# A change to a kernel

A Trainium2 kernel in raw Bass. Each change is traced through the code before it is run; then its result is given, and at the end why.

## The inputs

From the reference program:

~~~python
D_MODEL = 1024
BATCH = 1
SEQ = 128
DEPTH = 2
DEC_BATCH = 1
DEC_SEQ = 256
PAST_LEN = 128
GRID_W = 64
N_EVEN = (DEPTH + 1) // 2
N_ODD = DEPTH // 2
CHUNK = 128
Q_BLOCK = 128
RET_HEADS = 4
RET_DK = 128
RET_DV = 128
ML_HEADS = 4
ML_DK = 128
ML_DV = 128
GQA_HEADS = 8
GQA_KV_HEADS = 2
GQA_HD = 64
DIFF_HEADS = 4
DIFF_DH = 64
ROPE_THETA = 10000.0
PEER_HEADS = 8
N_KEYS = 128
N_EXPERTS = N_KEYS * N_KEYS
PK_DIM = 256
PK_TOPK = 16
PEER_BLOCK = 128
N_MOD = 6
ALPHA = (2 * DEPTH) ** 0.25
BETA = (8 * DEPTH) ** -0.25
LN_EPS = 1e-5
RMS_EPS = 1e-6
EVEN_WIDTHS = (RET_HEADS * RET_DK, RET_HEADS * RET_DK, RET_HEADS * RET_DV, RET_HEADS * RET_DV,
               ML_HEADS * ML_DK, ML_HEADS * ML_DK, ML_HEADS * ML_DV, ML_HEADS * ML_DV, 4 * ML_HEADS)
EVEN_IN = sum(EVEN_WIDTHS)
EVEN_MIX = RET_HEADS * RET_DV + ML_HEADS * ML_DV
ODD_IN = sum(ODD_WIDTHS)
ODD_MIX = GQA_HEADS * GQA_HD + DIFF_HEADS * 2 * DIFF_DH
~~~

The reference program's inputs, by name, type and shape:

~~~text
x_prompt: float32 [1, 128, 1024]
x_sample: float32 [1, 256, 1024]
state_ret: float32 [1, 1, 2, 4, 128, 128]
state_mlstm_C: float32 [1, 1, 2, 4, 128, 128]
state_mlstm_n: float32 [1, 1, 2, 4, 128]
state_mlstm_m: float32 [1, 1, 2, 4]
cache_gqa_k: float32 [1, 1, 128, 2, 64]
cache_gqa_v: float32 [1, 1, 128, 2, 64]
cache_diff_k: float32 [1, 1, 128, 4, 2, 64]
cache_diff_v: float32 [1, 1, 128, 4, 128]
c: float32 [1, 1024]
c_ctx: float32 [1024]
ada_w: float32 [2, 1024, 6144]
ada_b: float32 [2, 6144]
ln_g: float32 [2, 2, 1024]
ln_b: float32 [2, 2, 1024]
even_w_in: float32 [1, 1024, 4112]
even_b_gate: float32 [1, 16]
ret_decay_logit: float32 [1, 2, 4]
ret_gn_g: float32 [1, 512]
ml_gn_g: float32 [1, 512]
even_w_out: float32 [1, 1024, 1024]
odd_w_in: float32 [1, 1024, 2304]
q_norm_g: float32 [1, 64]
k_norm_g: float32 [1, 64]
diff_lambda: float32 [1, 4, 64]
diff_subln_g: float32 [1, 128]
odd_w_out: float32 [1, 1024, 1024]
peer_w_q: float32 [2, 1024, 2048]
peer_sub_keys: float32 [2, 2, 128, 128]
peer_u: float32 [2, 16384, 1024]
peer_v: float32 [2, 16384, 1024]
~~~

## The kernel

This version passes the check below. Parts that the changes do not touch are left out, as marked.

~~~python
from contextlib import ExitStack
import math
import numpy as np
import concourse.bass as bass
from concourse import mybir
from concourse.alu_op_type import AluOpType as ALU
F32 = mybir.dt.float32
F32R = mybir.dt.float32r
BF16 = mybir.dt.bfloat16
F16 = mybir.dt.float16
U32 = mybir.dt.uint32
ACT = mybir.ActivationFunctionType
AX = mybir.AxisListType.X
P = 128
D = 1024
KB = D // P
TT = 3
T = TT * P
DEPTH = 2
N_MOD = 6
H = 4
HW = H * P
GQ_HEADS, KV_HEADS, HD = 8, 2, 64
# ... lines 24 to 27 left out
CH = 512
EVEN_CH = 256
JC = 4
ADA_CH = N_MOD * D // CH
# ... lines 32 to 40 left out
C_IDENT, C_IOTA, C_KEEPF, C_KEEPB, C_RELF, C_RELB = (P * n for n in range(6))
# ... lines 42 to 46 left out
class Steps:
    def __init__(self, eng, sem):
        self.eng, self.sem, self.n = eng, sem, 0
    def mark(self, ins):
        self.n += 1
        ins.then_inc(self.sem, 1)
    def wait(self):
        self.eng.wait_ge(self.sem, self.n)
    def seq(self, ins):
        self.mark(ins)
        self.wait()
def build(nc, I, O):
# ... lines 59 to 76 left out
    with top:
        X = sb(top, "X", [P, TT, D])
        CST = sb(top, "CST", [P, C_ALL])
        MOD = sb(top, "MOD", [P, DEPTH, N_MOD * KB, 2])
        CT = sb(top, "cond_t", [P, KB, 2])
        CTZ = sb(top, "cond_slots", [P, KB, 14])
        B = sb(top, "ada_b_t", [P, DEPTH * N_MOD * KB])
        GATE = sb(top, "GATE", [P, 2, D])
        LNC = sb(top, "ln_cols", [P, 2, DEPTH * 2, KB])
        FOLD = sb(top, "ln_fold", [P, 2, KB, 2])
        ROOM = -(-nc.sbuf_base // 32) * 32
        WD = nc.dram_tensor("spread_gates", [P, T // TG, N_KEYS, TG], F32).ap()
        ident = CST[:, C_IDENT:C_IDENT + P]
        iota = CST[:, C_IOTA:C_IOTA + P]
        FIRST = 2 * ADA_CH // N_MOD * 2
        HALF_COLS = CH // 2
        def ada_half(l, m):
            n, hf = divmod(m, 2)
            return I["ada_w"][l * ADA_CH + n][:, :, HALF_COLS * hf:HALF_COLS * hf + HALF_COLS]
        def mod_half(pe, PR, AW, m, used):
            for kk in range(2):
                for i in range(4):
# ... lines 99 to 109 stand in the diff
            to = PM[:, part * 16:part * 16 + 16].rearrange("p (q c j) -> p c q j", q=4, c=2)
            for c in range(2):
                mm = pe.matmul(to[:, c], ROW[:, row, c * P:(c + 1) * P], PICK[:, 0:8], start=True, stop=True)
            mm.then_inc(turned, 1)
        def mod_add(dve, v, l, PM, a, b):
            c = slice(a * KB, b * KB)
            v.seq(dve.tensor_tensor(MOD[:, l, c, :], PM[:, 2 * a * KB:2 * b * KB].rearrange("p (c j) -> p c j", j=2),
                                    B[:, (l * N_MOD + a) * KB:(l * N_MOD + b) * KB].unsqueeze(2).broadcast_to([P, (b - a) * KB, 2]), ALU.add))
            for part in (1, 4):
                if a <= part < b:
                    m = MOD[:, l, part * KB:(part + 1) * KB, :]
                    v.seq(dve.tensor_scalar_add(m, m, 1.0))
# ... lines 122 to 124 left out
        def spread(row, n):
            return row.broadcast_to([P, n])
        def even_project(first_ada, HT, HH, HL, W, w_in, QKT, RV, RG, MVA, MO, LI, FF, RT, rows):
            DT, QD, KD, CD = RT
            LF, BB, CR, NM, EM, MM, ONE, SM, M0, COL, MC, WIN, WOLD = (rows[n] for n in (
                "log_f", "b_sum", "c_rows", "m_rows", "exp_m_rows", "run_max", "ones", "m_ends", "m0", "cols", "m_cols", "w_in", "w_old"))
            KINDS = ((0, 0), (0, 1), (1, 0), (2, 1))
            UNITS = [(t, d) for t in range(TT) for d in range(2)]
            with ExitStack() as st:
                SLOTS, PARTS, NCH = len(w_in), 2, 8 * HW // EVEN_CH
                HALVES = HW // EVEN_CH
                NT = 4 * HALVES
                PER = EVEN_CH // P
                WH, WL = (sb(st, n, [P, PARTS, KB, EVEN_CH], F32R) for n in ("even_w_hi", "even_w_lo"))
# ... lines 139 to 143 left out
                SG = sb(st, "sigmoid", [P, 2, EVEN_CH])
                REST = 2 * ADA_CH - FIRST
                GATE_AT = 6
                AW = sb(st, "ada_w_ring", [P, 2, KB, HALF_COLS])
                RING = 4
                A0 = nc.alloc_sbuf_tensor_at(unique("ada_w_first"), [P, RING, KB, HALF_COLS], F32, offset=first_ada)[:, :, :, :]
                E = sb(st, "cond_e", [P, KB, 2])
                LNR = sb(st, "ln_in_rows", [2 * DEPTH * 2 * KB, P])
                ROW = sb(st, "mod_rows", [P, 2, HALF_COLS])
                PICK = sb(st, "mod_pick", [P, 32])
                COLS = sb(st, "gate_cols", [P, KB, 2, P])
                PR = ps(st, "mod_row_ps", [P, 2, CH])
                PM = ps(st, "mod_ps", [P, N_MOD * KB * 2])
# ... lines 157 to 162 stand in the diff
                    sem(st, n) for n in ("small_in", "ident_in", "ada_b_in", "x_in", "consts_in", "ln_in", "ln_turned", "exp_cond",
                                         "cond_ready", "ada_first_used", "first_row", "first_turned"))
                (lnc_done, gates_taken, rows_zeroed, m_in, ln_done, m_ready, em_ready, cols_done, small_done, cols_ready, small_ready,
                 win_sub) = (sem(st, n) for n in (
                    "ln_cols_done", "gates_taken", "rows_zeroed", "m_in", "ln_done", "m_ready", "em_ready", "cols_done", "small_done",
                    "cols_ready", "small_ready", "win_sub"))
                slots_made = sem(st, "cond_slots_made")
                xt_done, xt_taken, mod_made, ht_made, h_split = (
                    sem(st, n) for n in ("x_turned", "x_taken", "first_mod_made", "ht_made", "h_split"))
                aw_used, row_ready, turned, rows_zero, pick_made, gate_mod, cols_made, gate_rows, gate_taken = (
                    sem(st, n) for n in ("ada_w_used", "row_ready", "turned", "rows_zero", "pick_made", "gate_mod", "gate_cols_made",
                                         "gate_rows", "gate_taken"))
                w_hi, w_lo = sem(st, "w_hi_ready"), sem(st, "w_lo_ready")
                gate_in, item_done, item_taken, zeroed, gates_done, logit_in, a_step, v_step, lg_ready, ex_done, sig_done, rg_in, ones_done = (
                    sem(st, n) for n in ("gate_in", "item_done", "item_taken", "zeroed", "gates_done",
                                         "logit_in", "a_step", "v_step", "lg_ready", "ex_done", "sig_done", "rg_in", "ones_done"))
                block = st.enter_context(nc.Block())
                def items(n):
                    return PER * n if n < NT else PER * NT + TT * (n - NT)
# ... lines 182 to 196 stand in the diff
                            sp.wait_ge(aw_used, n - 1)
                        sp.dma_start(AW[:, n % 2], ada_half(0, FIRST + n)).then_inc(aw_in[n % 2], 16)
                        if n + SLOTS < NCH:
                            sp.wait_ge(w_lo, n + 1)
                            sp.dma_start(W[:, n % SLOTS], I["even_w"][n + SLOTS]).then_inc(w_in[n % SLOTS], 16)
                @block.gpsimd
                def _(pool):
                    pool.memset(GW[:, :, :], 0.0).then_inc(zeroed, 1)
                    pool.memset(GB[:, :], 0.0).then_inc(zeroed, 1)
                    pool.memset(MVA[:, :, :, P:P + 1], 1.0).then_inc(ones_done, 1)
                    pool.wait_ge(zeroed, 2)
                    pool.wait_ge(first_used, FIRST - 1)
                    for kind, at in enumerate((0, 64, 32, 96)):
# ... lines 210 to 221 left out
                    pool.wait_ge(gate_mod, 1)
                    pool.tensor_copy(COLS[:, :, :, :], MOD[:, 0, 2 * KB:3 * KB, :].unsqueeze(3).broadcast_to([P, KB, 2, P])).then_inc(cols_made, 1)
                @block.tensor
                def _(pe):
                    def turn_x(kb):
                        if kb >= 4:
                            pe.wait_ge(xt_taken, kb - 3)
                        for t in range(TT):
                            mm = pe.transpose(PJ[:, kb % 4, t * P:(t + 1) * P], X[:, t, kb * P:(kb + 1) * P], ident)
# ... lines 231 to 271 stand in the diff
                                        mm = pe.matmul(PJ[:, item % 4, 0:T], w[:, k, i * P:(i + 1) * P], h[:, k, :], **at)
                                    else:
                                        mm = pe.matmul(PJ[:, item % 4, 0:EVEN_CH], h[:, k, i * P:(i + 1) * P], w[:, k, :], **at)
                            mm.then_inc(item_done, 1)
                        pe.wait_ge(aw_in[n % 2], 16 * (n // 2 + 1))
                        g, q = divmod(n, 4)
                        if n == 0:
                            pe.wait_ge(slots_made, 1)
                        if q == 0 and g >= 2:
                            pe.wait_ge(row_ready, g - 1)
                        for k in range(KB):
                            i = 32 * (k % 4)
                            mm = pe.matmul(PR[i:i + 8, g % 2, 0:HALF_COLS], cond_slot(k, q), AW[:, n % 2, k, :],
                                           start=(q == 0 and k < 4), stop=(q == 3 and k >= 4))
                        mm.then_inc(aw_used, 1)
                        if g and q == 0:
                            pe.wait_ge(row_ready, g)
                            if g == 2:
# ... lines 290 to 296 stand in the diff
                            mm.then_inc(gates_done, 1)
                        if n == 4:
                            pe.wait_ge(gates_taken, 2)
                            pe.wait_ge(m_ready, 1)
                            pe.wait_ge(em_ready, 1)
                            for i, rows_ in enumerate((CR, EM)):
                                for t in range(TT):
                                    mm = pe.transpose(PG[:, (i * TT + t) * R:(i * TT + t + 1) * R], rows_[:, t * P:(t + 1) * P],
                                                      CST[0:R, C_IDENT:C_IDENT + R])
                            for i in range(2 * H):
                                mm = pe.matmul(PG[:, 6 * R + i * 6:6 * R + (i + 1) * 6], CST[0:R, C_SEL + i * P:C_SEL + (i + 1) * P],
                                               SM[:, :, :].rearrange("p t j -> p (t j)"), start=True, stop=True)
                            mm.then_inc(small_done, 1)
                        if GATE_AT <= n < GATE_AT + 4:
                            c, half = divmod(n - GATE_AT, 2)
# ... lines 312 to 315 left out
                            for kb in range(4):
                                mm = pe.matmul(PG[:, kb * P:(kb + 1) * P], COLS[:, 4 * half + kb, c, :], ident, start=True, stop=True)
                            mm.then_inc(gate_rows, 1)
                    pe.wait_ge(row_ready, REST // 4)
                    part_columns(pe, PM, ROW, PICK, (REST // 4 - 1) % 2, N_MOD - 1, turned)
                @block.scalar
                def _(act):
                    def high_part(n):
                        act.wait_ge(w_in[n % SLOTS], 16 * (n // SLOTS + 1))
                        if n >= PARTS:
                            act.wait_ge(item_done, items(n - PARTS + 1))
                        act.activation(WH[:, n % PARTS], W[:, n % SLOTS], ACT.Copy).then_inc(w_hi, 1)
                    a = Steps(act, a_step)
                    act.dma_start(CST[:, 0:P], I["consts"][:, 0:P]).then_inc(ident_in, 16)
                    act.dma_start(B[:, :], I["ada_b_t"]).then_inc(bias_in, 16)
                    act.wait_ge(small_in, 16)
                    act.activation(E[:, :, :], CT[:, :, :], ACT.Exp, scale=-1.0).then_inc(e_done, 1)
# ... lines 333 to 352 stand in the diff
                    a.seq(act.activation(TMP[:, :], LG[:, 0, :], ACT.Abs))
                    a.seq(act.activation(TMP[:, :], TMP[:, :], ACT.Exp, scale=-1.0))
                    a.seq(act.activation(TMP[:, :], TMP[:, :], ACT.Ln, bias=1.0))
                    act.wait_ge(lg_ready, 2)
                    for n in range(2 * H):
                        lg, nlg, lg128 = LG[:, 1, n:n + 1], LG[:, 2, n:n + 1], LG[:, 3, n:n + 1]
                        rel = CST[:, C_RELF:C_RELF + P] if n < H else CST[:, C_RELB:C_RELB + P]
                        act.activation(EX[:, n, :], rel, ACT.Exp, scale=lg)
                        act.activation(QD[:, n, :], iota, ACT.Exp, scale=lg if n < H else nlg, bias=lg if n < H else lg128)
                        act.activation(KD[:, n:n + 1], CST[:, C_IDX + (n < H):C_IDX + (n < H) + 1], ACT.Exp, scale=lg)
                    act.activation(CD[:, :], LG[:, 3, :], ACT.Exp).then_inc(ex_done, 1)
                    for n in range(NCH):
                        if 2 <= n + 1 < NCH:
                            high_part(n + 1)
                        for i in range(items(n + 1) - items(n)):
                            item = items(n) + i
                            act.wait_ge(item_done, item + 1)
                            if n < NT:
                                act.activation(QKT[:, item, :], PJ[:, item % 4, 0:T], ACT.Copy,
                                               scale=P ** -0.5 if item // 4 % 2 else 1.0).then_inc(item_taken, 1)
                                continue
                            what, half = divmod(n - NT, HALVES)
                            t = i
                            src, at = PJ[:, item % 4, 0:EVEN_CH], slice(half * EVEN_CH, (half + 1) * EVEN_CH)
                            heads = slice(half * PER, (half + 1) * PER)
                            if what == 0:
                                act.activation(RV[:, t, heads, :], src.rearrange("p (h e) -> p h e", h=PER), ACT.Copy).then_inc(item_taken, 1)
                            elif what == 1:
                                g = half * TT + t
                                act.activation(RG[:, t, at], src, ACT.Copy).then_inc(rg_in, 1)
                                if g >= 2:
                                    act.wait_ge(sig_done, g - 1)
                                act.activation(SG[:, g % 2, :], src, ACT.Sigmoid).then_inc(item_taken, 1)
                            elif what == 2:
                                act.activation(MVA[:, t, heads, 0:P], src.rearrange("p (h e) -> p h e", h=PER), ACT.Copy).then_inc(item_taken, 1)
                            else:
                                act.activation(MO[:, t, at], src, ACT.Sigmoid).then_inc(item_taken, 1)
                        if n % 4 == 3:
                            g = n // 4
                            act.wait_ge(aw_used, n + 1)
                            if g >= 2:
                                act.wait_ge(turned, g - 1)
                            act.activation(ROW[:, g % 2, :], PR[:, g % 2, 0:HALF_COLS], ACT.Copy).then_inc(row_ready, 1)
                        if n == 0:
                            act.wait_ge(gates_done, 1)
                            act.activation(LI[:, :], PG[0:64, 0:T], ACT.Identity, bias=GB[0:64, :]).then_inc(gates_taken, 1)
                            act.activation(FF[:, :], PG[64:P, 0:T], ACT.Identity, bias=GB[64:P, :]).then_inc(gates_taken, 1)
# ... lines 400 to 402 left out
                            act.activation(LF[:, :], LF[:, :], ACT.Ln, bias=1.0).then_inc(ln_done, 1)
                        if n == 3:
                            act.wait_ge(m_ready, 1)
                            act.activation(EM[:, :], NM[:, :], ACT.Exp, scale=-1.0).then_inc(em_ready, 1)
# ... lines 407 to 410 left out
                        if GATE_AT <= n < GATE_AT + 4:
                            c, half = divmod(n - GATE_AT, 2)
                            act.wait_ge(gate_rows, n - GATE_AT + 1)
                            act.activation(GATE[:, c, half * CH:(half + 1) * CH], PG[:, :], ACT.Copy).then_inc(gate_taken, 1)
                @block.vector
                def _(dve):
                    def low_part(n):
                        dve.wait_ge(w_hi, n + 1)
                        dve.tensor_tensor(WL[:, n % PARTS], W[:, n % SLOTS], WH[:, n % PARTS].bitcast(F32), ALU.subtract).then_inc(w_lo, 1)
# ... lines 420 to 430 left out
                    def run_maxima():
                        dve.wait_ge(m_in, 32)
                        for t, d in ((0, 0), (0, 1), (1, 0), (2, 1), (2, 0), (1, 1)):
                            r = slice(32 * d, 32 * d + H)
                            last = lambda x, t: x[r, t * P + (0 if d else P - 1):t * P + (1 if d else P)]
                            if t:
                                first = (t == 1) == (d == 0)
                                before = 3 - t
                                v.seq(dve.tensor_copy(SM[r, t, 1:2], M0[r, :]) if first else
                                      dve.tensor_tensor(SM[r, t, 1:2], last(BB, before), last(MM, before), ALU.add))
# ... lines 441 to 443 left out
                        dve.tensor_tensor(NM[:, :], BB[:, :], MM[:, :], ALU.add).then_inc(m_ready, 1)
                    def take_columns():
                        dve.wait_ge(small_done, 1)
                        dve.tensor_copy(COL[:, :, :, :], PG[:, 0:6 * R].rearrange("p (n t r) -> p n t r", n=2, t=TT)).then_inc(cols_ready, 1)
                        dve.tensor_copy(MC[:, :, :, :], PG[:, 6 * R:6 * R + 48].rearrange("p (n t j) -> p n t j", n=2 * H, t=TT)).then_inc(small_ready, 1)
                        dve.wait_ge(cols_ready, 1)
                        dve.wait_ge(small_ready, 1)
                        for j, (t, d) in enumerate(KINDS[2:]):
                            m = MC[:, d * H:(d + 1) * H, t, :]
                            dve.tensor_tensor(WOLD[:, j, :], m[:, :, 1], m[:, :, 0], ALU.subtract).then_inc(win_sub, 1)
                        for n, (t, d) in enumerate(KINDS):
                            dve.tensor_tensor(WIN[:, n, :], COL[:, 0, t, 32 * d:32 * d + H], MC[:, d * H:(d + 1) * H, t, 0],
                                              ALU.subtract).then_inc(win_sub, 1)
                    v = Steps(dve, v_step)
                    for n in range(2):
                        dve.memset(PR[:, n, :], 0.0).then_inc(rows_zero, 1)
                    dve.wait_ge(e_done, 1)
                    v.seq(dve.tensor_scalar_add(E[:, :, :], E[:, :, :], 1.0))
                    v.seq(dve.reciprocal(E[:, :, :], E[:, :, :]))
                    dve.tensor_tensor(CT[:, :, :], CT[:, :, :], E[:, :, :], ALU.mult).then_inc(cond_ready, 1)
                    v.seq(dve.memset(CTZ[:, :, :], 0.0))
                    dve.wait_ge(cond_ready, 1)
                    dve.tensor_copy(CTZ[:, :, 6:8], CT[:, :, :]).then_inc(slots_made, 1)
                    dve.wait_ge(ident_in, 16)
                    dve.tensor_reduce(PICK[:, :], ident.rearrange("p (j c) -> p c j", j=4), AX, ALU.add).then_inc(pick_made, 1)
# ... lines 469 to 486 stand in the diff
                    dve.tensor_scalar_mul(LG[:, 3, :], LG[:, 1, :], float(P)).then_inc(lg_ready, 1)
                    dve.wait_ge(ex_done, 1)
                    for n in range(2 * H):
                        keep = CST[:, C_KEEPF:C_KEEPF + P] if n < H else CST[:, C_KEEPB:C_KEEPB + P]
                        v.mark(dve.tensor_tensor(EX[:, n, :], EX[:, n, :], keep, ALU.mult))
                    v.wait()
                    v.seq(dve.tensor_tensor(DT[:, :, :], EX[:, 0:H, :], EX[:, H:2 * H, :], ALU.add))
                    for n in range(NCH):
                        if 2 <= n + 1 < NCH:
                            low_part(n + 1)
                        what, half = divmod(n - NT, HALVES)
                        for t in range(TT if what == 1 else 0):
                            g = half * TT + t
                            dve.wait_ge(rg_in, g + 1)
                            dve.wait_ge(item_taken, items(n) + t + 1)
# ... lines 502 to 509 left out
                        if n == 5:
                            dve.wait_ge(turned, 1)
                            mod_add(dve, v, 0, PM, 2, 3)
                            dve.sem_inc(gate_mod, 1)
                    dve.wait_ge(sig_done, HALVES * TT)
                    dve.wait_ge(turned, REST // 4)
                    mod_add(dve, v, 0, PM, 3, N_MOD)
        def retention(QKT, RV, MIX, RT):
            DT, QD, KD, CD = RT
            with ExitStack() as st:
                S0 = sb(st, "state0", [P, 2, H, P])
                SU = sb(st, "state1", [P, 2, H, P])
                NS = sb(st, "prompt_state", [P, 2, H, P])
                AT = sb(st, "att_t", [P, 2, TT, P])
                QF = sb(st, "q_decayed", [P, 2, 2, 2, P])
                KR = sb(st, "k_decayed", [P, 2, 4, P])
                PA = ps(st, "att_ps", [P, 2, CH])
                PK = ps(st, "k_rows_ps", [P, 2, CH])
                PS = ps(st, "state_ps", [P, 2, CH])
                PO = ps(st, "out_ps", [P, 2, CH])
# ... lines 530 to 577 left out
                def _(act):
                    def rows(h):
# ... lines 580 to 582 left out
                        for n, (t, d) in enumerate(KINDS):
                            ins = act.activation(KR[:, h % 2, n, :], PK[:, h % 2, t * P:(t + 1) * P], ACT.Copy,
                                                 scale=KD[:, d * H + h:d * H + h + 1])
                        ins.then_inc(k_rows, 1)
                    rows(0)
                    rows(1)
                    for h in range(H):
                        act.wait_ge(o_done, h + 1)
                        act.activation(MIX[:, :, h, :], PO[:, h % 2, 0:T].rearrange("p (t e) -> p t e", t=TT),
                                       ACT.Copy).then_inc(o_taken, 1)
# ... lines 593 to 596 left out
                def _(dve):
                    def begin(h):
# ... lines 599 to 601 left out
                        dve.tensor_tensor(AT[:, h % 2, :, :], PA[:, h % 2, 0:T].rearrange("p (t l) -> p t l", t=TT),
                                          DT[:, h:h + 1, :].broadcast_to([P, TT, P]), ALU.mult).then_inc(att_t, 1)
                        for d in range(2):
                            ins = dve.tensor_tensor(QF[:, h % 2, d, :, :], QKT[:, h, P:T].rearrange("p (t l) -> p t l", t=2),
                                                    QD[:, d * H + h:d * H + h + 1, :].broadcast_to([P, 2, P]), ALU.mult)
                        ins.then_inc(q_dec, 1)
# ... lines 608 to 610 left out
                    for h in range(H):
                        dve.wait_ge(st_done, h + 1)
                        dve.tensor_copy(NS[:, :, h, :], PS[:, h % 2, 0:2 * P].rearrange("p (d e) -> p d e", d=2))
                        for d in range(2):
                            ins = dve.scalar_tensor_tensor(SU[:, d, h, :], S0[:, d, h, :], CD[:, d * H + h:d * H + h + 1],
                                                           PS[:, h % 2, (2 + d) * P:(3 + d) * P], ALU.mult, ALU.add)
                        ins.then_inc(st_taken, 1)
# ... lines 618 to 639 left out
        def norm_apply(act, t, S, root_in, root_out, scaled, normed):
# ... lines 641 to 643 left out
            for half in range(2):
                x = X[:, t, half * CH:(half + 1) * CH]
                act.activation(x, x, ACT.Identity, scale=S[2][:, t, 2:3], bias=S[2][:, t, 3:4]).then_inc(normed, 1)
        def turn_tile(pe, PO, t, normed, turned):
            for half in range(2):
# ... lines 649 to 652 left out
                mm.then_inc(turned, 1)
        def fold_tile(act, PO, HT, t, turned, taken):
            c = COND[t]
            act.wait_ge(turned, 2 * t + 1)
            for kb in range(4):
                ins = act.activation(HT[:, t, kb, :], PO[:, t, 0, kb * P:(kb + 1) * P], ACT.Identity,
                                     scale=FOLD[:, 0, kb, c:c + 1], bias=FOLD[:, 1, kb, c:c + 1])
            ins.then_inc(taken, 1)
        def split_tile(dve, v, PO, HT, HH, HL, t, turned, taken):
            at, c = slice(t * P, (t + 1) * P), COND[t]
            dve.wait_ge(turned, 2 * t + 2)
# ... lines 664 to 679 left out
        def out_project(MIX, MT, W, w_in, l, HH, HL, ahead, behind, RG=None):
            with ExitStack() as st:
                S = norm_tiles(st)
                HT = sb(st, "next_ht", [P, TT, KB, P])
# ... lines 684 to 774 left out
        def out_project_split(MIX, MH, W, w_at, w_in, l, HH, HL, ahead, behind):
            with ExitStack() as st:
                S = norm_tiles(st)
                at = -(-nc.sbuf_base // 32) * 32
                HT = sb(st, "next_ht", [P, TT, KB, P])
                ML = nc.alloc_sbuf_tensor_at(unique("mix_lo"), [P, TT, KB, P], F32R, offset=at)[:, :, :, :]
                WH = [nc.alloc_sbuf_tensor_at(unique("w_out_hi"), [P, 4, CH], F32R, offset=ROOM + o)[:, :, :] for o in (160256, 168448)]
                WH.append(sb(st, "w_out_hi", [P, 4, CH], F32R)[:, :, :])
                WL = nc.alloc_sbuf_tensor_at(unique("w_out_lo"), [P, 2, KB, CH], F32R, offset=w_at)[:, :, :, :]
# ... lines 784 to 791 left out
                PIECES = 2 * KB // 2
# ... lines 793 to 928 left out
        def peer_front(l, M, shared, ada):
            (HH, HL, U, UH, UL, HG, V0, W0, PH_, HD, u_in, uh, ul, h_done, g_done, v0_in, w0_in, WQ, KEY, wq_in, key_in, hg_out) = shared
            with ExitStack() as st:
# ... lines 932 to 959 left out
                R = M.at("second_gated", M.phase + 12288, [P, 3, 2, 16, P], F16)
# ... lines 961 to 975 left out
                PS = ps(early, "score_ps", [P, CH])
                if ada is not None:
                    PIECES, SLOTS = 4 * ADA_CH, 4
                    AW = M.at("ada_w_ring", M.v0, [P, SLOTS, 4, 256])
                    ROW, PICK = take["mod_rows"], take["mod_pick"]
                    PR = ps(early, "mod_row_ps", [P, 2, CH])
                    PM = ps(early, "mod_ps", [P, N_MOD * KB * 2])
                    aw_in = [sem(st, f"ada_w_in{n}") for n in range(SLOTS)]
                    aw_used, row_done, row_ready, mod_turned, rows_zero, pick_made, mod_made = (sem(st, n) for n in (
# ... lines 985 to 1151 left out
                def _(act):
# ... lines 1153 to 1167 left out
                    def high_part(n):
                        if n % JC == 0:
                            act.wait_ge(u_in[n // JC % 2], 16 * (n // (2 * JC) + 1))
                        act.activation(UH[:, n % 2, :], U[n // JC % 2][:, n % JC, :], ACT.Copy).then_inc(uh, 1)
# ... lines 1172 to 1236 left out
                def _(dve):
# ... lines 1238 to 1242 left out
                    def low_part(n):
                        dve.wait_ge(uh, n + 1)
                        dve.tensor_tensor(UL[:, n % 2, :], U[n // JC % 2][:, n % JC, :], UH[:, n % 2, :].bitcast(F32),
                                          ALU.subtract).then_inc(ul, 1)
# ... lines 1247 to 1299 left out
                    def key_sums(t, c):
                        ins = dve.tensor_reduce(GS[:, t, 1 + c, :], EQ[:, :, :], AX, ALU.add)
# ... lines 1302 to 1325 left out
                    def one_hots(h):
# ... lines 1327 to 1336 left out
                        for part, g in enumerate((G1, G2)):
                            ins = dve.tensor_tensor(pairs(R[:, h % 3, part]), pairs(R[:, h % 3, 1]), each(g), ALU.mult)
# ... lines 1339 to 1411 left out
        def peer_experts(l, M, shared, out, behind, next_h):
            (HH, HL, U, UH, UL, HG, V0, W0, PH_, HD, u_in, uh, ul, h_done, g_done, v0_in, w0_in, WQ, KEY, wq_in, key_in, hg_out) = shared
            with ExitStack() as st:
# ... lines 1415 to 1425 left out
                HT = M.at("next_ht", M.phase + 6144, [P, TT, KB, P])
                NHH, NHL = next_h if out is None else (None, None)
                V, W = (V0, V1), (W0, W1)
                PO = ps(st, "out_ps", [P, TT, 2, CH])
                v_in, w_in = (v0_in, sem(st, "v_in1")), (w0_in, sem(st, "w_in1"))
# ... lines 1431 to 1518 left out
                def _(act):
                    def high_part(n):
                        if n % JC == 0:
                            act.wait_ge(u_in[n // JC % 2], 16 * (n // (2 * JC) + 1))
                        act.activation(UH[:, n % 2, :], U[n // JC % 2][:, n % JC, :], ACT.Copy).then_inc(uh, 1)
# ... lines 1524 to 1564 left out
                def _(dve):
                    v = Steps(dve, v_step)
                    def low_part(n):
                        dve.wait_ge(uh, n + 1)
                        dve.tensor_tensor(UL[:, n % 2, :], U[n // JC % 2][:, n % JC, :], UH[:, n % 2, :].bitcast(F32),
                                          ALU.subtract).then_inc(ul, 1)
# ... lines 1571 to 1616 left out
        def peer_buffers(l):
            M = Map(ROOM, nc.sbuf_usable_end - ROOM)
# ... lines 1619 to 1621 left out
            HG = M.at("hidden_ring", 0, [P, 2, 4, T])
            HH = M.at("h_hi", 12288, [P, KB, T], F32R)
            HL = M.at("h_lo", 24576, [P, KB, T], F32R)
            U = tuple(M.at(f"u_slot{n}", M.u + 16384 * n, [P, JC, KB * P]) for n in range(2))
            WQ = M.at("peer_wq", M.wq, [P, 2, KB, 256])
            KEY = M.at("keys_t", M.wq + 16384, [P, 2, N_KEYS])
# ... lines 1628 to 1634 left out
        def peer(l, buffers, out=None, behind=(), next_h=None):
            with ExitStack() as st:
                M, HH, HL, U, HG, WQ, KEY, u_in, wq_in, key_in = buffers[:10]
# ... lines 1638 to 1642 left out
                HD = nc.dram_tensor(unique("hidden_early"), [P, EARLY // 4, 4, T], F32).ap()
# ... lines 1644 to 1650 left out
        def odd_project(HH, HL, W, w_in, Z, GS, LN, COLS, ctx):
            with ExitStack() as st:
                SLOTS, PARTS, NW = len(w_in), 2, W[0].shape[-1]
                NCH = Z.shape[-1] // NW
                QK_CH, ROPE_CH = -(-(GQ_HEADS + KV_HEADS) * HD // NW), -(-ROPE_HEADS * HD // NW)
                WH, WL = (sb(st, n, [P, PARTS, KB, NW], F32R) for n in ("odd_w_hi", "odd_w_lo"))
# ... lines 1657 to 1659 left out
                MS = sb(st, "mean_square", [P, TT, NN])
                RO = sb(st, "rotated", [P, 4, ROPE_HEADS, 32])
                PJ = ps(st, "proj_ps", [P, 4, CH])
                PG = ps(st, "gate_ps", [P, 2, 2, CH])
# ... lines 1664 to 1666 left out
                w_hi, w_lo = sem(st, "w_hi_ready"), sem(st, "w_lo_ready")
# ... lines 1668 to 1698 left out
                def _(pe):
                    for n in range(NCH):
# ... lines 1701 to 1708 left out
                        for t in range(TT):
                            item = n * TT + t
# ... lines 1711 to 1721 left out
                def _(act):
                    def high_part(n):
                        act.wait_ge(w_in[n % SLOTS], 16 * (n // SLOTS + 1))
                        if n >= PARTS:
                            act.wait_ge(done, TT * (n - PARTS + 1))
                        for a in range(0, KB, 4):
                            act.activation(WH[:, n % PARTS, a:a + 4], W[n % SLOTS][:, a:a + 4], ACT.Copy).then_inc(w_hi, 1)
                    act.dma_start(QG[:, :], spread(I["qk_norm_g"], 2 * HD)).then_inc(g_in, 16)
                    high_part(0)
                    for n in range(NCH):
                        if n + 1 < NCH:
                            high_part(n + 1)
                        for t in range(TT):
                            item = n * TT + t
# ... lines 1736 to 1745 left out
                def _(dve):
                    def low_part(n):
                        for a in range(0, KB, 4):
                            dve.wait_ge(w_hi, 2 * n + a // 4 + 1)
                            dve.tensor_tensor(WL[:, n % PARTS, a:a + 4], W[n % SLOTS][:, a:a + 4], WH[:, n % PARTS, a:a + 4].bitcast(F32),
                                              ALU.subtract).then_inc(w_lo, 1)
# ... lines 1752 to 1768 left out
                    def rotate():
                        dve.wait_ge(taken, TT * ROPE_CH)
                        for t in range(TT):
# ... lines 1772 to 1783 left out
                            for g in range(2):
                                ins = dve.tensor_copy(GS[:, t, g * HD:(g + 1) * HD], Z[:, t, 512 + (1 - g) * HD:512 + (2 - g) * HD])
# ... lines 1786 to 1800 left out
        def attend(Z, GS, MIX, ctx, ahead):
            with ExitStack() as st:
# ... lines 1803 to 1805 left out
                E = sb(st, "exp_s", [P, 2, 2, 3 * P])
                ET = sb(st, "exp_t", [P, 2, 2, 3 * P])
                MX = sb(st, "row_max", [P, 2, 2])
                SB = 4
                SU = sb(st, "row_sum", [P, SB, 2])
# ... lines 1811 to 1814 left out
                MS = sb(st, "mean_square", [P, TT, H])
                PS = ps(st, "score_ps", [P, 2, 2, CH])
                PT = ps(st, "exp_t_ps", [P, 2, CH])
                PO = ps(st, "o_ps", [P, 2, CH])
# ... lines 1819 to 1837 left out
                def _(pe):
# ... lines 1839 to 1847 left out
                    def scores(n):
# ... lines 1849 to 1852 left out
                        for c in range(2):
                            r = slice(c * HD, (c + 1) * HD)
                            kb = (0 if u // 2 == c else 1) if u < 4 else 2 + u - 4
# ... lines 1856 to 1888 left out
                def _(act):
# ... lines 1890 to 1894 left out
                    def exps(n):
# ... lines 1896 to 1902 left out
                        for c in range(2):
                            ins = act.activation(E[:, n % 2, c, 0:m], PS[:, n % 2, c, 0:m], ACT.Exp, scale=HD ** -0.5,
                                                 bias=MX[:, n % 2, c:c + 1], accum_out=SU[:, n % SB, c:c + 1])
# ... lines 1906 to 1933 left out
                def _(dve):
# ... lines 1935 to 1968 left out
                    def head_gains(t):
                        dve.wait_ge(root_out, t + 1)
                        v.seq(dve.reciprocal(MS[:, t, :], MS[:, t, :]))
                        for h in range(H):
                            m = MIX[:, t, 4 + h, :]
                            ins = dve.scalar_tensor_tensor(m, m, MS[:, t, h:h + 1], SG[:, :], ALU.mult, ALU.mult)
# ... lines 1975 to 1993 left out
        def mlstm(QKT, MVA, MO, MIX, rows, ahead):
            NM, MM, COL, MC, WIN, WOLD = (rows[n] for n in ("m_rows", "run_max", "cols", "m_cols", "w_in", "w_old"))
            with ExitStack() as st:
                C0 = sb(st, "mstate0", [P, 2, H, P + 1])
                CU = sb(st, "mstate1", [P, 2, H, P + 1])
                NC = sb(st, "prompt_mstate", [P, 2, H, P + 1])
                AM = sb(st, "att_masked", [P, 2, H, TT, P])
                EE = sb(st, "exp_w", [P, TT, 2, H, P])
                QS = sb(st, "q_scaled", [P, 2, 2, H, P])
                KW = sb(st, "k_weighed", [P, 2, 4, P])
# ... lines 2004 to 2006 left out
                PA = ps(st, "att_ps", [P, 2, CH])
                PK = ps(st, "k_ps", [P, CH])
# ... lines 2009 to 2094 left out
                def _(act):
                    def weigh_k(h):
# ... lines 2097 to 2099 left out
                        for n, (t, d) in enumerate(KINDS):
                            ins = act.activation(KW[:, h % 2, n, :], PK[:, t * P:(t + 1) * P], ACT.Copy, scale=WIN[:, n, h:h + 1])
# ... lines 2102 to 2133 left out
                def _(dve):
# ... lines 2135 to 2147 left out
                    def masks(h):
                        dve.wait_ge(att_done, h + 1)
                        for d in range(2):
                            keep = CST[:, (C_KEEPB if d else C_KEEPF):(C_KEEPB if d else C_KEEPF) + P]
                            ins = dve.tensor_tensor(AM[:, d, h, :, :], PA[:, h % 2, 0:T].rearrange("p (t l) -> p t l", t=TT),
                                                    keep.unsqueeze(1).broadcast_to([P, TT, P]), ALU.mult)
                        ins.then_inc(att_taken, 1)
                    def take_states(h):
                        dve.wait_ge(cu_done, h + 1)
                        dve.tensor_copy(NC[:, :, h, :], PC[:, 0, 0:2 * (P + 1)].rearrange("p (d e) -> p d e", d=2)).then_inc(nc_taken, 1)
                        for d in range(2):
                            ins = dve.scalar_tensor_tensor(CU[:, d, h, :], C0[:, d, h, :], WOLD[:, d, h:h + 1],
# ... lines 2160 to 2201 left out
        with ExitStack() as ev:
            ht_at = -(-nc.sbuf_base // 32) * 32
            HT = sb(ev, "HT", [P, KB, T])
            first_ada = -(-nc.sbuf_base // 32) * 32
            QKT = sb(ev, "qk_t", [P, 4 * H, T])
# ... lines 2207 to 2224 left out
            with ExitStack() as pr:
                SLOTS = 2
                HH = sb(pr, "h_hi", [P, KB, T], F32R)
                HL = sb(pr, "h_lo", [P, KB, T], F32R)
                W = sb(pr, "even_w_ring", [P, SLOTS, KB, EVEN_CH])
                w_in = [sem(pr, f"even_w_in{n}") for n in range(SLOTS)]
# ... lines 2231 to 2238 left out
            M, HH, HL, U, HG, WQ, KEY, u_in, wq_in, key_in, wq, u, key = bufs
# ... lines 2240 to 2287 left out
        at = pos[t * P:(t + 1) * P]
# ... lines 2289 to 2300 left out
    part = [w[:, n * HW:(n + 1) * HW] for n in range(8)]
# ... lines 2302 to 2348 left out
    I = {n: nc.dram_tensor(f"in_{n}", v.shape, mybir.dt.from_np(v.dtype), kind="ExternalInput").ap()
         for n, v in arrays.items()}
# ... lines 2351 to 2359 left out
~~~

## The check

Each version is built for the chip and then run in the instruction-level simulator with its race detector on. The run must end, and the outputs must be finite and agree with the reference within bounds. A version can fail by a data race, a semaphore race, a deadlock, NaN or inf, wrong values, a read of memory that it has not written, or a refusal by the build. The simulator fills memory that was never written with NaN and refuses most reads of bytes that still belong to an earlier tile.

## Change 1, to the kernel above

~~~diff
--- before.py
+++ after.py
@@ -99,11 +99,6 @@
                     mm = pe.matmul(PR[32 * i:32 * i + 2, m % 2, 0:HALF_COLS], CT[:, 4 * kk + i, :], AW[:, 4 * kk + i, :],
                                    start=(kk == 0), stop=(kk == 1))
             mm.then_inc(used, 1)
-        def mod_columns(pe, PM, ROW, PICK, m, turned):
-            for c in range(2):
-                at = (m * 2 + c) * 2
-                mm = pe.matmul(PM[:, at:at + 2], ROW[:, m % 2, c * P:(c + 1) * P], PICK[:, 0:2], start=True, stop=True)
-            mm.then_inc(turned, 1)
         def cond_slot(k, q):
             return CTZ[:, k, 6 - 2 * q:14 - 2 * q]
         def part_columns(pe, PM, ROW, PICK, row, part, turned):
@@ -157,6 +152,9 @@
                 PJ = ps(st, "proj_ps", [P, 4, CH])
                 PG = ps(st, "gates_ps", [P, CH])
                 assert REST == NCH and GATE_AT + 4 < NCH
+                PAIRED = [a + g for g in range(FIRST // 2) for a in (0, FIRST // 2)]
+                PAIRS = len(PAIRED) // 2
+                assert PER * SLOTS == 4 and KB == 2 * PAIRS
                 aw_in = [sem(st, f"ada_w_in{n}") for n in range(2)]
                 first_in = [sem(st, f"ada_first_in{n}") for n in range(RING)]
                 small_in, ident_in, bias_in, x_in, cst_in, ln_in, ln_turned, e_done, cond_ready, first_used, first_row, first_turned = (
@@ -182,15 +180,14 @@
                 @block.sync
                 def _(sp):
                     sp.dma_start(CT[:, :, :], I["cond_t"]).then_inc(small_in, 16)
-                    for m in range(FIRST):
-                        if m == RING:
-                            for t in range(TT):
-                                sp.dma_start(X[:, t, :], I["x"][t]).then_inc(x_in, 16)
-                        if m >= RING:
-                            sp.wait_ge(first_used, m - RING + 1)
-                        sp.dma_start(A0[:, m % RING], ada_half(0, m)).then_inc(first_in[m % RING], 16)
-                    for n in range(SLOTS):
-                        sp.dma_start(W[:, n], I["even_w"][n]).then_inc(w_in[n], 16)
+                    for t in range(TT):
+                        sp.dma_start(X[:, t, :], I["x"][t]).then_inc(x_in, 16)
+                    for i, m in enumerate(PAIRED):
+                        if i % 2 == 0 and i // 2 < SLOTS:
+                            sp.dma_start(W[:, i // 2], I["even_w"][i // 2]).then_inc(w_in[i // 2], 16)
+                        if i >= RING:
+                            sp.wait_ge(first_used, i - RING + 1)
+                        sp.dma_start(A0[:, i % RING], ada_half(0, m)).then_inc(first_in[i % RING], 16)
                     sp.dma_start(CST[:, P:C_ALL], I["consts"][:, P:C_ALL]).then_inc(cst_in, 16)
                     for n in range(NCH):
                         if n >= 2:
@@ -231,41 +228,59 @@
                         mm.then_inc(xt_done, 1)
                     pe.wait_ge(cond_ready, 1)
                     pe.wait_ge(rows_zero, 2)
-                    for m in range(FIRST):
-                        pe.wait_ge(first_in[m % RING], 16 * (m // RING + 1))
-                        if m >= 2:
-                            pe.wait_ge(first_row, m - 1)
-                        mod_half(pe, PR, A0[:, m % RING], m, first_used)
-                        if m:
-                            if m == 1:
-                                pe.wait_ge(pick_made, 1)
-                            pe.wait_ge(first_row, m)
-                            mod_columns(pe, PM, ROW, PICK, m - 1, first_turned)
-                        if m in (RING - 1, RING):
-                            pe.wait_ge(x_in, 16 * TT)
-                            for kb in range(4 * (m - RING + 1), 4 * (m - RING + 2)):
-                                turn_x(kb)
-                        elif 0 < m < FIRST - 1:
-                            for _ in range(5):
-                                pe.matmul(PG[:, 0:P], ident, ident, start=True, stop=True)
-                    pe.wait_ge(first_row, FIRST)
-                    mod_columns(pe, PM, ROW, PICK, FIRST - 1, first_turned)
-                    for _ in range(8):
-                        pe.matmul(PG[:, 0:P], ident, ident, start=True, stop=True)
+                    def first_mod(i):
+                        pe.wait_ge(first_in[i % RING], 16 * (i // RING + 1))
+                        if i >= 2:
+                            pe.wait_ge(first_row, i - 1)
+                        mod_half(pe, PR, A0[:, i % RING], i, first_used)
+                    def first_columns(i):
+                        pe.wait_ge(first_row, i + 1)
+                        for c in range(2):
+                            at = (PAIRED[i] * 2 + c) * 2
+                            mm = pe.matmul(PM[:, at:at + 2], ROW[:, i % 2, c * P:(c + 1) * P], PICK[:, 0:2], start=True, stop=True)
+                        mm.then_inc(first_turned, 1)
+                    def first_products(g):
+                        for item in range(PER * SLOTS):
+                            n, i = divmod(item, PER)
+                            if g == 0 and i == 0:
+                                pe.wait_ge(w_hi, n + 1)
+                                pe.wait_ge(w_lo, n + 1)
+                            for k in (2 * g, 2 * g + 1):
+                                if item == 0:
+                                    pe.wait_ge(h_split, k + 1)
+                                for part, (w, h) in enumerate(((WH, HH), (WH, HL), (WL, HH))):
+                                    mm = pe.matmul(PJ[:, item, 0:T], w[:, n, k, i * P:(i + 1) * P], h[:, k, :],
+                                                   start=(k == 0 and part == 0), stop=(k == KB - 1 and part == 2))
+                            if g == PAIRS - 1:
+                                mm.then_inc(item_done, 1)
+                    def keep_warm(n):
+                        for _ in range(n):
+                            pe.matmul(PG[:, 0:P], ident, ident, start=True, stop=True)
+                    pe.wait_ge(pick_made, 1)
+                    pe.wait_ge(x_in, 16 * TT)
+                    for kb in range(KB):
+                        turn_x(kb)
                     pe.wait_ge(ln_in, 32)
                     pe.transpose(PG[:, 0:2 * DEPTH * 2 * KB], LNR[:, :],
                                  CST[0:2 * DEPTH * 2 * KB, C_IDENT:C_IDENT + 2 * DEPTH * 2 * KB]).then_inc(ln_turned, 1)
+                    pe.wait_ge(lnc_done, 1)
+                    keep_warm(6)
+                    pe.wait_ge(xt_taken, KB)
+                    for g in range(PAIRS):
+                        first_mod(2 * g)
+                        first_mod(2 * g + 1)
+                        first_columns(2 * g)
+                        first_columns(2 * g + 1)
+                        keep_warm(4)
+                        first_products(g)
                     for n in range(NCH):
                         pe.wait_ge(w_hi, n + 1)
                         pe.wait_ge(w_lo, n + 1)
                         hi, lo = WH[:, n % PARTS], WL[:, n % PARTS]
-                        for i in range(items(n + 1) - items(n)):
+                        for i in range(items(n + 1) - items(n) if n >= SLOTS else 0):
                             item = items(n) + i
-                            if item >= 4:
-                                pe.wait_ge(item_taken, item - 3)
+                            pe.wait_ge(item_taken, item - 3)
                             for k in range(KB):
-                                if item == 0:
-                                    pe.wait_ge(h_split, k + 1)
                                 for part, (w, h) in enumerate(((hi, HH), (hi, HL), (lo, HH))):
                                     at = dict(start=(k == 0 and part == 0), stop=(k == KB - 1 and part == 2))
                                     if n < NT:
@@ -290,7 +305,6 @@
                                 pe.wait_ge(gate_mod, 1)
                             part_columns(pe, PM, ROW, PICK, (g - 1) % 2, 1 + g, turned)
                         if n == 0:
-                            pe.wait_ge(lnc_done, 1)
                             pe.wait_ge(gate_in, 8 * 16)
                             for k in range(KB):
                                 mm = pe.matmul(PG[:, 0:T], GW[:, k, :], HT[:, k, :], start=(k == 0), stop=(k == KB - 1))
@@ -333,20 +347,22 @@
                     n = DEPTH * 2 * KB
                     act.dma_start(LNR[0:n, :], I["ln_g"].rearrange("l i (k p) -> (l i k) p", p=P)).then_inc(ln_in, 16)
                     act.dma_start(LNR[n:2 * n, :], I["ln_b"].rearrange("l i (k p) -> (l i k) p", p=P)).then_inc(ln_in, 16)
-                    for m in range(FIRST):
-                        act.wait_ge(first_used, m + 1)
-                        if m >= 2:
-                            act.wait_ge(first_turned, m - 1)
-                        act.activation(ROW[:, m % 2, :], PR[:, m % 2, 0:HALF_COLS], ACT.Copy).then_inc(first_row, 1)
                     high_part(0)
-                    act.wait_ge(mod_made, 1)
-                    for kb in range(KB):
-                        act.wait_ge(xt_taken, kb + 1)
-                        for c, at in enumerate((slice(0, P), slice(P, T))):
-                            ins = act.activation(HT[:, kb, at], HT[:, kb, at], ACT.Identity, scale=MOD[:, 0, KB + kb, c:c + 1],
-                                                 bias=MOD[:, 0, kb, c:c + 1])
-                        ins.then_inc(ht_made, 1)
-                    high_part(1)
+                    for g in range(PAIRS):
+                        for i in (2 * g, 2 * g + 1):
+                            act.wait_ge(first_used, i + 1)
+                            if i >= 2:
+                                act.wait_ge(first_turned, i - 1)
+                            act.activation(ROW[:, i % 2, :], PR[:, i % 2, 0:HALF_COLS], ACT.Copy).then_inc(first_row, 1)
+                        act.wait_ge(mod_made, g + 1)
+                        for kb in (2 * g, 2 * g + 1):
+                            act.wait_ge(xt_taken, kb + 1)
+                            for c, at in enumerate((slice(0, P), slice(P, T))):
+                                ins = act.activation(HT[:, kb, at], HT[:, kb, at], ACT.Identity, scale=MOD[:, 0, KB + kb, c:c + 1],
+                                                     bias=MOD[:, 0, kb, c:c + 1])
+                            ins.then_inc(ht_made, 1)
+                        if g == 0:
+                            high_part(1)
                     act.dma_start(LG[:, 0, :], spread(I["ret_logit"], 2 * H)).then_inc(logit_in, 16)
                     act.wait_ge(logit_in, 16)
                     act.wait_ge(cst_in, 16)
@@ -469,18 +485,25 @@
                     for kb in range(KB):
                         dve.wait_ge(xt_done, kb + 1)
                         dve.tensor_copy(HT[:, kb, :], PJ[:, kb % 4, 0:T]).then_inc(xt_taken, 1)
-                    dve.wait_ge(bias_in, 16)
-                    dve.wait_ge(first_turned, FIRST)
-                    mod_add(dve, v, 0, PM, 0, 2)
-                    dve.sem_inc(mod_made, 1)
-                    low_part(0)
-                    for kb in range(KB):
-                        dve.wait_ge(ht_made, kb + 1)
-                        v.seq(dve.tensor_copy(HH[:, kb, :], HT[:, kb, :]))
-                        dve.tensor_tensor(HL[:, kb, :], HT[:, kb, :], HH[:, kb, :].bitcast(F32), ALU.subtract).then_inc(h_split, 1)
-                    low_part(1)
                     dve.wait_ge(ln_turned, 1)
                     dve.tensor_copy(LNC[:, :, :, :].rearrange("p a n k -> p (a n k)"), PG[:, 0:2 * DEPTH * 2 * KB]).then_inc(lnc_done, 1)
+                    low_part(0)
+                    dve.wait_ge(bias_in, 16)
+                    parts = lambda x: x.rearrange("p (a k) j -> p a k j", a=2)
+                    mods, sums = parts(MOD[:, 0, 0:2 * KB, :]), parts(PM[:, 0:4 * KB].rearrange("p (c j) -> p c j", j=2))
+                    bias = B[:, 0:2 * KB].rearrange("p (a k) -> p a k", a=2)
+                    for g in range(PAIRS):
+                        ks = slice(2 * g, 2 * g + 2)
+                        dve.wait_ge(first_turned, 2 * g + 2)
+                        v.seq(dve.tensor_tensor(mods[:, :, ks, :], sums[:, :, ks, :], bias[:, :, ks].unsqueeze(3).broadcast_to([P, 2, 2, 2]), ALU.add))
+                        m = MOD[:, 0, KB + 2 * g:KB + 2 * g + 2, :]
+                        dve.tensor_scalar_add(m, m, 1.0).then_inc(mod_made, 1)
+                        for kb in (2 * g, 2 * g + 1):
+                            dve.wait_ge(ht_made, kb + 1)
+                            v.seq(dve.tensor_copy(HH[:, kb, :], HT[:, kb, :]))
+                            dve.tensor_tensor(HL[:, kb, :], HT[:, kb, :], HH[:, kb, :].bitcast(F32), ALU.subtract).then_inc(h_split, 1)
+                        if g == 0:
+                            low_part(1)
                     dve.wait_ge(a_step, 3)
                     v.seq(dve.scalar_tensor_tensor(LG[:, 1, :], LG[:, 0, :], 0.0, TMP[:, :], ALU.min, ALU.subtract))
                     dve.tensor_scalar_mul(LG[:, 2, :], LG[:, 1, :], -1.0).then_inc(lg_ready, 1)
~~~

### Trace

1. The hunks, in the diff's order:
   - `mod_columns` is deleted.
   - `PAIRED`, `PAIRS` and an assert are added.
   - Sync: `X` is loaded first, then `A0` in `PAIRED` order, with `W` slots 0 and 1 among them.
   - Tensor: all `turn_x` calls and the `LNR` transpose come first. Then four rounds of `first_mod`, `first_columns`, `keep_warm` and `first_products` touch `PR`, `PM`, `PG`, `PJ`. The main loop skips items for n < `SLOTS`.
   - The `lnc_done` wait moves earlier.
   - Scalar: row copies and `HT` scaling run by pair, with `high_part(1)` after pair 0.
   - Vector: the `LNC` copy and `low_part(0)` move up; `MOD`, `HH`, `HL` are made by pair, and `mod_made` now counts 1 to 4.

2. Constants. `ADA_CH` = 6144/512 = 12 and `FIRST` = 24//6*2 = 8. `PAIRED` = 0,4,1,5,2,6,3,7 and `PAIRS` = 4. `PER` = 2 and `SLOTS` = 2, so both parts of the assert hold. Half m spans 256 columns, two blocks of 128. Pair g therefore carries shift blocks 2g, 2g+1 and scale blocks 2g, 2g+1. For m = 4, `at` is 16 and 18, where part 1 begins in `PM`. The mapping is right.

3. Deleted name. Do printed lines still call `mod_columns`? Its two printed calls are removed and the later ones use `part_columns`. Much of the `peer_front` body is left out and cannot be checked.

4. Sync. At i = 0 and 2, `W[:, 0]` and `W[:, 1]` are issued without a wait. At i = 4 it waits `first_used` >= 1, at i = 7 >= 4. `A0[:, i % RING]` is thus refilled only after its earlier reader finished. Each `first_in` slot gets 16 then 32, and its second DMA starts only after Tensor passed the first wait, so two flights never share a count. `x_in` reaches 48 and is waited as `16 * TT`.

5. Tensor prologue. Is `ident` loaded before `turn_x`? `pe.wait_ge(pick_made, 1)` follows Vector's `ident_in` wait, so it is. Blocks 4 to 7 wait `xt_taken` 1 to 4 before reusing `PJ` banks. The transpose into `PG` raises `ln_turned`; Vector copies `PG` and raises `lnc_done`; Tensor waits that before `keep_warm(6)` overwrites `PG`. The removed wait before the gate matmul is subsumed by this earlier one.

6. `PR` and `ROW`. For i = 0, 1 there is no reuse wait, while `rows_zero` >= 2 covers the memsets. At i = 2, `first_row` >= 1 means `PR[:, 0]` was copied. At i = 7, `first_row` >= 6 means i = 5 was copied. Scalar's write of `ROW[:, i % 2]` waits `first_turned` >= i-1, so columns of i-2 are done. Scalar reads one `PR` bank while Tensor writes the other. Later main-loop writes to both banks follow `first_columns(6)` and `(7)`, which waited `first_row` 7 and 8.

7. `PM` is one bank. Can Tensor write pair g+1 while Vector reads pair g? The next write follows `first_products(g)`, whose item 0 waits `h_split` >= 2g+1 and 2g+2. Vector raises these only after `v.seq(dve.tensor_tensor(mods...` has completed. For g = 0 the count is 2, for g = 3 it is 8. That chain separates the accesses, which matters because the Trainium skill's PSUM page makes any engine pair on one bank and quadrant a collision, even at disjoint columns.

8. `first_products`. Items 0 to 3 take `PJ` banks 0 to 3, 384 fp32 each, within 512. `start` is set once per item, at k = 0 part 0, and `stop` at k = 7 part 2. Do interleaved groups clear one another? The PSUM page gives the clear the extent of one bank in the quadrants written, and each item owns its bank; `PR`, `PM` and `PG` are others. Banks total 2+1+4+1 = 8. `xt_taken` >= `KB` covers Vector's reads of the same banks before the first product.

9. Weights and waits for ever. Scalar runs `high_part(0)` first, needing only `w_in[0]`. Vector's `low_part(0)` needs `w_hi` 1. Tensor's first pair needs neither. Then Scalar raises `first_row` 2, Tensor `first_turned` 2, Vector `mod_made` 1, Scalar `ht_made` 2, Vector `h_split` 2. Scalar then does `high_part(1)` and Vector `low_part(1)`; Tensor items 2 and 3 wait `w_hi`/`w_lo` 2. Round 1 needs nothing later in that order. Round 3 closes with `item_done` = 4. The pool wait for `first_used` 7 is met in round 3, which does not depend on the gate loads.

10. Main loop. n = 0 and 1 have no items but keep the `AW` work and the gate matmul. At n = 2, item 4 waits `item_taken` >= 1, which Scalar gives at its n = 0. `high_part(2)` waits `item_done` >= 2; items 0 and 1 are then complete over all k, so `WH[:, 0]` is free, and `low_part(2)` follows `w_hi` 3. Item counts and indices are unbroken.

11. Vector operands. The outputs and sums are `[P, 2, 2, 2]` views; `bias` becomes `[P, 2, 2, 2]` with step 0 last, three free dimensions. The scalar-operand page calls the tensor-tensor layout three 3-D patterns, and partitions are held separately, so it fits. Only one tensor input lies in PSUM. The +1 follows `v.seq`, hence the sum has landed; `mod_made` g+1 thus covers shift and scale. `HT` scaling waits `xt_taken`, the split waits `ht_made`, and `HL` follows a completed `HH`.

12. Overlay. `A0` spans 4*8*256*4 = 32768 bytes from `QKT`'s start. `QKT` (24576) is first written after `item_done` 1, behind every `first_mod`. `HH` is now written while `A0` is live. It is allocated after `QKT` by `sb`; the next 8192 bytes are in left-out allocations. `RV`, `RG`, `MVA` and `MO` are not allocated on any printed line, so their place cannot be confirmed; nothing printed shows an overlap.

13. Weighing. No failure follows from the printed lines. The riskiest access is Vector's read of `PM` beside Tensor's later column writes, closed by `pe.wait_ge(h_split, k + 1)`. The remaining doubt is the left-out users of the deleted name and the overlay's tail. The forecast is that the version passes.

Verdict before the run: it passes the check (chance of passing: 84 in 100).

### Result

The version passed the check. It also gave the right result on a Trainium2 chip.

## Why change 1 passed

A near version failed with a data race:

~~~text
RaceCondition: Single-core race (core 0)
READ(CST_1) without proper synchronization with prior op WRITE(CST_1) that updates ident_in_1 to 16, but this READ only waited on ident_in_1 >= 0. The prior op is SDMA packets on HWDGE queue of Activation (qActDynamicHW) engines 0,1,2,3,4,5,6,7,8,9,10,11,12,13,14,15 (#0 on engine 0).
Prior Instruction I-1587 : ACT DMACopy out=[dt.float32@CST_1_set:[[1922, 128], [1, 128]]] in=[dt.float32@in_consts_set:[[1922, 128], [1, 128]]] queue=qActDynamicHW mode=Copy oob_is_err=True cce_op=AluOpType.bypass single_packet=False ant_dge_precooked=True  update:S[ident_in_1]+=16
[cut]
~~~

From that version to this one:

~~~diff
--- before.py
+++ after.py
@@ -235,6 +235,4 @@
                         mod_half(pe, PR, A0[:, i % RING], i, first_used)
                     def first_columns(i):
-                        if i == 0:
-                            pe.wait_ge(pick_made, 1)
                         pe.wait_ge(first_row, i + 1)
                         for c in range(2):
@@ -259,4 +257,5 @@
                         for _ in range(n):
                             pe.matmul(PG[:, 0:P], ident, ident, start=True, stop=True)
+                    pe.wait_ge(pick_made, 1)
                     pe.wait_ge(x_in, 16 * TT)
                     for kb in range(KB):
~~~

The weak place is the first Tensor use of `ident`, a view of `CST[:, 0:P]`. Scalar's queue loads it: `act.dma_start(CST[:, 0:P], ...).then_inc(ident_in, 16)`. Before the change, `turn_x` first ran at m = 3, behind the `pick_made` wait at m = 1. Now all eight `turn_x` calls open Tensor's work, and `pe.wait_ge(x_in, 16 * TT)` covers only `X`.

The line that keeps it right is `pe.wait_ge(pick_made, 1)` ahead of that wait. Vector raises `pick_made` with a reduce that reads `ident` after `dve.wait_ge(ident_in, 16)`, so Tensor's reads are ordered behind the load through Vector. The DMA page of the Trainium skill states the rule: only the full 16 means that all data has landed.

The near version kept the wait inside `first_columns`, at i == 0, after the transposes and `keep_warm(6)`. Its message gives a READ of `CST_1` that waited only on `ident_in_1 >= 0`, against the Activation queue's DMA of 128 columns into it. The reading instruction is cut off; likely it is the first transpose in `turn_x`. Moving the wait is the only difference between the two versions.

The trace in hindsight. The forecast was right. Step 5 decided it: it asked whether `ident` is loaded before `turn_x` and closed that with `pe.wait_ge(pick_made, 1)`, the line whose late position failed in the near version. Step 13 instead ranked the `PM` reads beside later column writes as riskiest; no run shows that access failing. Steps 3 and 12 left doubts on left-out lines: other users of `mod_columns`, and the 8192 bytes of `A0` beyond `QKT`. The pass shows that neither broke this run; it does not show the unseen layout.

To carry over. When a change moves a constant's first use to the front of an engine's stream, check that the wait on that constant's load, direct or through another engine's semaphore, moves ahead of it; here the wait on the other operand's load, `x_in`, does not cover it.
